# A change to a kernel

A Trainium2 kernel in Tile. Each change is traced through the code before it is run; then its result is given, and at the end why.

## The inputs

From the reference program:

~~~python
D_MODEL = 1024
BATCH = 1
SEQ = 256
DEPTH = 2
HEAD_DIM = 64
ROPE_DIM = HEAD_DIM // 4
ROPE_THETA = 500000.0
NORM_EPS = 1e-6
Q_BLOCK = 128
SCALE = HEAD_DIM ** -0.5
NEG = -1e30
FORCE = 1e9
NSA_HEADS = 5
CMP_BLOCK = 32
CMP_STRIDE = 16
CMP_HIDDEN = 128
SLC_BLOCK = 64
SLC_TOPN = 16
WIN = 512
DSA_HEADS = 5
IDX_HEADS = 8
IDX_DIM = 32
IDX_ROPE_DIM = IDX_DIM // 4
DSA_TOPK_MAX = 256
DIL_PAIRS = ((128, 1), (512, 4), (2048, 16))
DIL_HEADS_PER_GROUP = 2
DIL_HEADS = len(DIL_PAIRS) * DIL_HEADS_PER_GROUP
DIL_KEYS = DIL_PAIRS[0][0] // DIL_PAIRS[0][1] + 1
D_MIX = (NSA_HEADS + DSA_HEADS + DIL_HEADS) * HEAD_DIM
D_FF = 2816
CONV_WIDTH = 3
IN_SPLITS = (
    NSA_HEADS * HEAD_DIM,
    HEAD_DIM, HEAD_DIM,
    HEAD_DIM, HEAD_DIM,
    HEAD_DIM, HEAD_DIM,
    3 * NSA_HEADS,
    DSA_HEADS * HEAD_DIM, HEAD_DIM, HEAD_DIM,
    IDX_HEADS * IDX_DIM, IDX_DIM, IDX_HEADS,
    DIL_HEADS * HEAD_DIM, DIL_HEADS * HEAD_DIM, DIL_HEADS * HEAD_DIM,
)
GDN_CHUNK = 64
def setup_inputs(seed=0):
    out = dict(first_inputs(seed))
    for name, value in second_inputs(seed + 1).items():
        if name != "x":
            out[name + "_2"] = value
    return out
def setup_inputs(seed=0):
    import zlib
    import numpy as np
    out = dict(_drawn_inputs(seed))
    spreads = {}
    factors = {'cmp_pos': 6.229,
     'norm2_g': 3.509,
     'conv_b': 4.936,
     'final_g': 5.023,
     'ada_b_2': 3.641,
     'gdn_norm_2': 26.247,
     'mlstm_i_bias_2': 64.0,
     'mlstm_norm_2': 8.0}
    for name, (base, spread) in spreads.items():
        noise = np.random.default_rng([zlib.crc32(name.encode()), seed]).standard_normal(out[name].shape)
        drawn = base * np.exp(spread * noise) if base else spread * noise
        out[name] = __import__('jax').numpy.asarray(drawn.astype(out[name].dtype))
    for name, factor in factors.items():
        out[name] = (out[name] * factor).astype(out[name].dtype)
    return out
~~~

## The kernel

This version passes the check below. Parts that the changes do not touch are left out, as marked.

~~~python
import math
from contextlib import ExitStack
import ml_dtypes
import numpy as np
import concourse.bass as bass
import concourse.tile as tile
from concourse import mybir
from concourse._compat import with_exitstack
F32 = mybir.dt.float32
F32R = mybir.dt.float32r
BF16 = mybir.dt.bfloat16
AF = mybir.ActivationFunctionType
ALU = mybir.AluOpType
AX = mybir.AxisListType
PSUM = bass.MemoryType.PSUM
P = 128
T = 256
# ... lines 18 to 21 left out
HD = 64
SC = HD ** -0.5
# ... lines 24 to 46 left out
def _const_table():
# ... lines 48 to 57 left out
        same = (p[:, None] - p[None, :]) % r == 0
# ... lines 59 to 94 left out
    first = ("tri", "rc", "rs", "ric", "ris", "cmpm", "sel")
    out = []
    for keys in ([k for k in parts if k not in first], first):
        off, at = {}, 0
# ... lines 99 to 101 left out
        out.append((np.concatenate([parts[k].astype(np.float32) for k in keys], 1), off))
    return out + [masks.astype(ml_dtypes.bfloat16)]
(CONST, COFF), (CONST1, COFF1), MASKS = _const_table()
def _layout(I):
# ... lines 106 to 109 left out
    col = lambda v: c(v.reshape(v.shape[:-1] + (v.shape[-1] // P, P)).swapaxes(-1, -2))
# ... lines 111 to 113 left out
    offs, at = {}, 0
# ... lines 115 to 137 left out
    def down(w):
        s = w.shape[:-2]
# ... lines 140 to 150 left out
    out["adab"] = col(g("ada_b"))
    out["lng"] = col(g("ln_g"))
    out["lnb"] = col(g("ln_b"))
    out["w13"] = up(g("ffn_w13"))
    out["w2"] = down(g("ffn_w2"))
    out["wo2"] = wout(g("w_out").reshape(2, 16, HD, D)[:, MIX2].reshape(2, D, D))
    w = g("w_in")
    gates = np.zeros((2, D, P), w.dtype)
    for r, at in ((0, 1152), (32, 1158), (64, 3474), (96, 3468)):
        gates[:, :, r:r + 6] = w[:, :, at:at + 6]
    fm = np.concatenate([gates, w[:, :, 0:1152], w[:, :, 1548:2060], w[:, :, 2316:3084]], 2)
    out["wf"] = c(fm.reshape(2, KT, P, 10, 2, P).transpose(0, 3, 2, 4, 1, 5).reshape(2, 10, P, 2048))
    for name, at, n in (("wz", 1164, 384), ("wvb", 2060, 256), ("wvc", 3084, 384), ("woc", 3480, 384)):
        out[name] = c(w[:, :, at:at + n].reshape(2, 2, 4, P, n).transpose(0, 1, 3, 2, 4).reshape(2, 2, P, 4 * n))
# ... lines 165 to 172 left out
    out["gnorm"] = c(np.broadcast_to(g("gdn_norm")[:, None, :], (2, P, HD)))
# ... lines 174 to 176 left out
def model(ctx: ExitStack, tc: tile.TileContext, A, plan):
    nc = tc.nc
    V, S, G, E = nc.vector, nc.scalar, nc.gpsimd, nc.tensor
    cp = ctx.enter_context(tc.tile_pool(name="const", bufs=1))
    wp = ctx.enter_context(tc.tile_pool(name="weights", bufs=3))
    sp = ctx.enter_context(tc.tile_pool(name="state", bufs=1))
    tp = ctx.enter_context(tc.tile_pool(name="temps", bufs=3))
    pp = ctx.enter_context(tc.tile_pool(name="psum", bufs=1, space=PSUM))
# ... lines 185 to 189 left out
    early = [wp.tile([P, 1760], F32, tag="wraw", name="wraw", bufs=2)]
# ... lines 191 to 194 left out
    cst = cp.tile([P, CONST.shape[1]], F32, name="cst")
# ... lines 196 to 203 left out
    ident, ones = C("ident"), C("ones")
# ... lines 205 to 207 left out
    tritb = cp.tile([P, P], BF16, name="tritb")
    G.tensor_copy(tritb, C("triT"))
    identb = cp.tile([P, P], BF16, name="identb")
    G.tensor_copy(identb, ident)
    tc.cur_priority = now
    trib = cp.tile([P, P], BF16, name="trib")
    def small(name, shape):
        t = cp.tile([P] + list(shape), F32, name="sm_" + name)
        nc.scalar.dma_start(t, A[name])
        return t
    def bank(tag, n, name):
        return pp.tile([P, 512], F32, tag=tag, name=name, bufs=n)
# ... lines 220 to 241 stand in the diff
        if block[0] == 1:
            return (mm_t, s_t, mm_t, pt_t, s_t, mm_t, s_t, o_t)[wide[0] % 8](name)
        return (mm_t, s_t, mm_t, pt_t, mm_t, s_t, o_t)[wide[0] % 7](name)
    def at_once(steps, ahead=5000, n=1):
        now = tc.cur_priority
        tc.cur_priority = now - ahead
        with ExitStack() as after:
            for j, step in enumerate(steps):
                ins = step()
                if j < n:
                    after.enter_context(tc.issue_after(ins.ins))
        tc.cur_priority = now
    more = [wp]
    cnt = [0]
    turn = [0]
    of = [None]
    z = lambda k: of[0][k]
    on = lambda op: G if z(op) == "G" else V
    def move(op, dst, src):
        if z(op) == "S":
            S.copy(dst, src)
        else:
            on(op).tensor_copy(dst, src)
# ... lines 265 to 276 left out
    def raw_t(shape):
        turn[0] += 1
        return more[(turn[0] - 1) // 2 % len(more)].tile(shape, F32, tag="wraw", name="wraw", bufs=2)
    def wload(ap, n, cuts=None, calm=False, pool=""):
        if early:
            raw = early.pop()
# ... lines 283 to 286 left out
        if (len(more) > 1 or spare[0]) and not calm:
            beside(quota[1])
        cuts = cuts or (n // 2, n // 2)
        out, at = [], 0
        for w in cuts:
            r = raw[:, at:at + w]
            at += w
            cnt[0] += 1
            q, n = (more[1], 2) if len(more) > 1 and cnt[0] % 6 > 3 else (wp, 4)
            h = q.tile([P, w], F32R, tag="wh", name="wh", bufs=n)
            S.copy(h, r)
            lo = q.tile([P, w], F32R, tag="wl", name="wl", bufs=n)
            (G if pool[len(out):len(out) + 1] == "G" else V).tensor_tensor(lo, r, h.bitcast(F32), ALU.subtract)
            out.append((h, lo))
# ... lines 301 to 303 left out
    def split(hi, lo, src):
        S.copy(hi, src)
        V.tensor_tensor(lo, src, hi.bitcast(F32), ALU.subtract)
    def mm3(ps, ah, al, bh, bl, first, last):
        E.matmul(ps, ah, bh, start=first, stop=False)
        E.matmul(ps, ah, bl, start=False, stop=False)
        E.matmul(ps, al, bh, start=False, stop=last)
# ... lines 311 to 314 left out
    def big(j, shape, dt, name):
        return sp.tile(shape, dt, tag=f"big{j}", name=name)
    tpm = [None]
    class Stats:
# ... lines 319 to 330 left out
        def add(self, x, late=0, two=False):
# ... lines 332 to 334 left out
            sq = self.acc[:, 0, :] if k == 0 else cur
            if self.p is not None:
# ... lines 337 to 340 left out
                else:
                    S.mul(xh, x, pk)
# ... lines 343 to 345 left out
            S.activation(sq, x, AF.Square)
            if 0 < k < KT - 1:
                V.tensor_tensor(self.acc[:, 0, :], self.acc[:, 0, :], sq, ALU.add)
# ... lines 349 to 356 left out
            if k == KT - 1:
                self.ps = s_t("stat")
                tc.cur_priority = now + late
                if self.tok:
                    for tt in range(2):
                        ts = slice(tt * P, tt * P + P)
# ... lines 363 to 367 left out
                todo = [(0, self.acc[:, 0, :]), (0, sq)]
                if self.mean:
                    todo[1:1] = [(T, self.acc[:, 1, :]), (T, x)]
                for j, (o, a) in enumerate(todo):
                    E.matmul(self.ps[:, o:o + T], ones, a, start=j == 0, stop=a is sq or a is x, skip_group_check=True)
                tc.cur_priority = now
        def mean_rstd(self):
            m = tp.tile([P, T], F32, tag="mean", name="mean", bufs=1)
            r = tp.tile([P, T], F32, tag="rstd", name="rstd", bufs=1)
            S.activation(r, self.ps[:, T:], AF.Square, scale=1.0 / D)
# ... lines 378 to 380 left out
            S.activation(r, r, AF.Exp, scale=-0.5)
            return m, r
        def rstd(self):
            n = 2 if self.tok else T
            r = tp.tile([P, n], F32, tag="rtok" if self.tok else "rstd", name="rstd", bufs=1)
            S.activation(r, self.ps[:, 0:P:64] if self.tok else self.ps[:, 0:T], AF.Ln, bias=eps6, scale=1.0 / D)
            S.activation(r, r, AF.Exp, scale=-0.5)
# ... lines 388 to 393 left out
    def accumulate(ps, wh, wl, hh, hl, k0, n, last, together=False):
        sl = lambda k: slice(k * P, k * P + P)
        low = lambda k: E.matmul(ps, wl[:, sl(k)], hh[:, k0 + k, :], start=False, stop=last and k == n - 1)
# ... lines 397 to 403 left out
    def fm_cols(pre, ap, name, gets, pool=""):
        out = []
        for c, (wh, wl) in enumerate(wload(ap, 2048, pool=pool)):
            ps = gets[c](name)[:, 0:T + 2]
            accumulate(ps, wh, wl, pre[0], pre[1], 0, KT, True, True)
            out.append(ps)
        return out
    def fm_pair(hh, hl, ap, name, get=None, together=False, pool=""):
        ps = (get or mm_t)(name).rearrange("p (c t) -> p c t", c=2)
        for c, (wh, wl) in enumerate(wload(ap, 2048, pool=pool)):
# ... lines 414 to 419 stand in the diff
            allot(z("share"), 34)
            ffn_in(mp, hh, hl, up, down, conv, r, begin, pre)
            more.pop()
    def ffn_in(mp, hh, hl, up, down, conv, r, begin, pre):
        mh = mp.tile([P, NF, T], F32R, tag="mh", name="mh")
        ml = mp.tile([P, NF, T], F32R, tag="ml", name="ml")
        for f in range(NF):
            first = pre is not None and f < z("npre")
            if first:
# ... lines 429 to 433 left out
            if conv is not None:
# ... lines 435 to 439 left out
                S.activation(y, a, AF.Identity, bias=cw[:, 3:4], scale=cw[:, 2:3])
# ... lines 441 to 444 left out
            elif first:
# ... lines 446 to 452 left out
            m = mp.tile([P, T], F32, tag="md", name="md", bufs=3)
            if first:
# ... lines 455 to 460 left out
        for n in range(KT):
            ps = any_t("down")[:, :T]
            k = 0
            for hf in range(2):
                for wh, wl in wload(down[n, hf], 1408, (768, 640), n > KT - 3):
                    m = wh.shape[1] // P
# ... lines 467 to 472 left out
    def proj_tok(hh, hl, ap, n, l, pool=("", "")):
        ps = [mm_t("pt"), mm_t("pt")]
        k = 0
        for hf in range(2):
            for wh, wl in wload(ap[l, hf], 4 * n, pool=pool[hf]):
                for kk in range(2):
                    s = slice(kk * n, kk * n + n)
                    for tt in range(2):
                        ts = slice(tt * P, tt * P + P)
# ... lines 482 to 484 left out
    def rope(dst, src, h, r, cname):
        a, b = C(cname + "c"), C(cname + "s")
        a = a.rearrange("p (t r) -> p t r", t=2)[:, :, None, :].to_broadcast([P, 2, h, r])
        b = b.rearrange("p (t r) -> p t r", t=2)[:, :, None, :].to_broadcast([P, 2, h, r])
# ... lines 489 to 491 left out
        for tt in range(2):
            V.tensor_tensor(t1[:, tt], src[:, tt], a[:, tt], ALU.mult)
            V.tensor_tensor(t2[:, tt, :, 0:q], src[:, tt, :, q:r], b[:, tt, :, 0:q], ALU.mult)
            V.tensor_tensor(t2[:, tt, :, q:r], src[:, tt, :, 0:q], b[:, tt, :, q:r], ALU.mult)
            V.tensor_tensor(dst[:, tt], t1[:, tt], t2[:, tt], ALU.add)
    def to_T(dst, srcs, scale=None):
        for i in range(0, len(srcs), 2):
            grp = srcs[i:i + 2]
            ps = pt_t("tr")
            w = grp[0].shape[2]
            for j, s in enumerate(grp):
                for tt in range(2):
                    E.transpose(ps[:w, j * T + tt * P:j * T + tt * P + P], s[:, tt, :], ident)
            d = dst[:w, i:i + len(grp), :]
            s = ps[:w, :len(grp) * T].rearrange("p (a t) -> p a t", t=T)
            if scale is None:
# ... lines 508 to 517 stand in the diff
                steps.append(lambda ps=ps: E.matmul(ps.rearrange("p (b s) -> p b s", b=3)[:, 0:3:2, :], identb, trib[:, None, :].to_broadcast([P, 2, P]),
                                                    start=True, stop=False, skip_group_check=True))
            else:
                steps.append(lambda ps=ps: E.matmul(ps, mask[0], mask[1], start=True, stop=False, skip_group_check=True))
        for tt in (1, 0):
            W = P * (tt + 1)
# ... lines 524 to 530 stand in the diff
            c = slice(tt * P, tt * P + P * (tt + 1))
            for j, ps in enumerate(pss):
                V.tensor_reduce(md[:, 0, tt, j:j + 1], ps[:, c], AX.X, ALU.max, negate=True)
                S.activation(p[:, j, c], ps[:, c], AF.Exp, bias=md[:, 0, tt, j:j + 1], accum_out=md[:, 1, tt, j:j + 1])
        return p, md
    def recip(md, n, gate=None):
        c = tpm[0].tile([P, 2, 2], F32, tag="cf", name="cf", bufs=4)
        V.reciprocal(c[:, :, 0:n], md[:, 1, :, 0:n])
# ... lines 539 to 545 stand in the diff
                if block[0] == 1 and z("pc")[2 * j + tt] == "S":
                    S.mul(w, w, c[:, tt, j:j + 1])
                else:
                    V.tensor_scalar(w, w, c[:, tt, j:j + 1], None, ALU.mult)
        pts = tpm[0].tile([P, 768], F32, tag="pts", name="pts", bufs=2 if block[0] == 1 else 1)
        for b in range(2):
            pt = pt_t()
            w = T if b == 0 else P
            for j in range(n):
                for i in range(w // P):
                    src = p[:, j, i * P:i * P + P] if b == 0 else p[:, j, 2 * P:3 * P]
                    E.transpose(pt[:, j * w + i * P:j * w + i * P + P], src, ident)
            nc.any.tensor_copy(pts[:, b * 512:b * 512 + n * w], pt[:, 0:n * w])
        steps = []
# ... lines 560 to 581 stand in the diff
        G.memset(win, 0.0)
        ps = proj_tok(hh, hl, A["wi0"], 440, l, z("w")[0])
        k0 = mp.tile([P, 2, 440], F32, tag="k0", name="k0")
        for tt in range(2):
            S.mul(k0[:, tt, :], ps[tt][:, :440], rt[:, tt:tt + 1])
# ... lines 587 to 591 left out
        S.activation(gate, k0[:, :, 296:312], AF.Exp, scale=-1.0)
        V.tensor_scalar(gate, gate, 1.0, None, ALU.add)
        V.reciprocal(gate, gate)
        gate5 = mp.tile([P, 3, 2, 5], F32, tag="gate5", name="gate5")
        V.tensor_copy(gate5, gate[:, :, 0:15].rearrange("p t (h b) -> p b t h", b=3))
        ik4 = mp.tile([P, 2, 4, 32], F32, tag="ik4", name="ik4")
        G.tensor_copy(ik4, k0[:, :, None, 256:288].to_broadcast([P, 2, 4, 32]))
        iqT = mp.tile([P, 2, T], F32, tag="iqT", name="iqT")
        to_T(iqT, [k0[:, :, 0:128], k0[:, :, 128:256]])
        kvT = mp.tile([P, T], F32, tag="kvT", name="kvT")
        ps = pt_t("tr")
        for tt in range(2):
            E.transpose(ps[:, tt * P:tt * P + P], ik4[:, tt].rearrange("p a d -> p (a d)"), ident)
            E.transpose(ps[:, T + tt * P:T + tt * P + P], k0[:, tt, 312:440], ident)
        ikT = mp.tile([P, T], F32, tag="ikT", name="ikT")
        nc.any.tensor_copy(ikT, ps[:, 0:T])
        nc.any.tensor_copy(kvT, ps[:, T:])
# ... lines 609 to 613 left out
        for b in range(2):
            n = 15
            src = kv[:, b * 16:b * 16 + 240].rearrange("p (n j) -> p j n", j=16)
            for c in range(2):
                r = slice(c * 64, c * 64 + 64)
                V.tensor_tensor(win[r, b * 16:b * 16 + 16, c * 16:c * 16 + n], src[r], cpos[r, b * 16:b * 16 + 16, None].to_broadcast([64, 16, n]), ALU.add)
        hps = o_t("hid")
        w1 = []
        for b in range(2):
# ... lines 623 to 627 left out
            w1.append(t)
        now = tc.cur_priority
        tc.cur_priority = now - 600
        for j in range(31, -1, -1):
            o = j % 4 * 32
            E.matmul(hps[o:o + 32, 0:P], win[:, j, :], w1[j // 16][:, (j % 16) * P:(j % 16) * P + P],
                     start=j >= 28, stop=j < 4, tile_position=(0, o))
# ... lines 635 to 637 left out
        xps = pt_t("hidT")
# ... lines 639 to 645 left out
        S.activation(hy, hy, AF.Exp, scale=-2.0 * math.sqrt(2.0 / math.pi))
# ... lines 647 to 650 left out
        V.tensor_copy(hidT[:, 1, 1:4, :], hidT[:, 1, 0:1, :].to_broadcast([P, 3, 32]))
        w2 = tpm[0].tile([P, 192], F32, tag="cw2", name="cw2", bufs=1)
        nc.scalar.dma_start(w2, A["cw2"][l])
        cps = pt_t("kvc")
        E.matmul(cps[:, 0:16], w2[:, 0:128], hidT[:, 0, 0, 0:16], start=True, stop=True)
        for j in range(2):
            r = slice(j * 64, j * 64 + 64)
            V.tensor_scalar(kcd[r, j, :], cps[r, 0:16], SC, None, ALU.mult)
        cps = pt_t("kvc")
        E.matmul(cps[:, 0:64], hidT[:, 1].rearrange("p a n -> p (a n)"), w2[:, 128:192], start=True, stop=True)
        for j in range(4):
            r = slice(j * 32, j * 32 + 32)
            nc.any.tensor_copy(vcd[r, j, :], cps[r, 0:64])
        tc.cur_priority += z("x") - mb[0]
        mb[0] = z("x")
        selb = mp.tile([P, 384], BF16, tag="selb", name="selb")
        for tt in (0, 1):
            W = P * (tt + 1)
            acc = mp.tile([P, W], F32, tag=f"iacc{tt}", name="iacc")
            pss = [t("ix")[:, 0:2 * W].rearrange("p (h w) -> p h w", w=W) for t in (o_t, s_t, s_t, s_t)]
            at_once([lambda i=i, j=j: E.matmul(pss[j][:, i, :], iqT[j * 32:j * 32 + 32, i, tt * P:tt * P + P], ikT[j * 32:j * 32 + 32, 0:W],
                                               start=True, stop=True, skip_group_check=True, tile_position=(j * 32, 0))
                     for i in range(2) for j in (3, 2, 1, 0)])
            for j, ps in enumerate(pss):
                rl = tpm[0].tile([P, 2, W], F32, tag="rl", name="rl", bufs=2)
                S.activation(rl, ps, AF.Relu)
                for i in range(2):
                    h = i * 4 + j
                    if h == 0:
                        if tt:
                            V.tensor_scalar(acc[:, 0:P], rl[:, 0, 0:P], wix[:, tt, 0:1], None, ALU.mult)
                        V.scalar_tensor_tensor(acc[:, tt * P:W], rl[:, 0, tt * P:W], wix[:, tt, 0:1], C("tri"), ALU.mult, ALU.add)
# ... lines 683 to 689 left out
            V.scalar_tensor_tensor(selb[:, tt * P:tt * P + W], acc, -2e30, later[:, T - W:T], ALU.is_gt, ALU.add)
# ... lines 691 to 693 left out
        ps = proj_tok(hh, hl, A["wi1"], 512, l, z("w")[1])
        k1 = mp.tile([P, 2, 512], F32, tag="k1", name="k1")
        for tt in range(2):
            S.mul(k1[:, tt, :], ps[tt], rt[:, tt:tt + 1])
        v = k1.rearrange("p t (h d) -> p t h d", d=HD)[:, :, :, 0:16]
        rope(v, v, 8, 16, "r")
# ... lines 700 to 708 stand in the diff
        k2 = mp.tile([P, 2, 512], F32, tag="k2", name="k2")
        for tt in range(2):
# ... lines 711 to 722 stand in the diff
        spare[0] = adaw
        allot(z("share"), 6)
        tc.cur_priority += z("n") - mb[0]
        mb[0] = z("n")
        om = mp.tile([P, 5, T], F32, tag="om", name="om")
        cps = s_t("sc")[:, 0:160].rearrange("p (t h n) -> p t h n", t=2, h=5)
# ... lines 729 to 735 stand in the diff
        mx = mp.tile([P, 2, 5], F32, tag="cmx", name="cmx")
        b16 = lambda: mx[:, :, :, None].to_broadcast([P, 2, 5, 16])
        V.tensor_reduce(mx, sc, AX.X, ALU.max)
        V.tensor_scalar(mx, mx, -1e29, None, ALU.max)
        V.tensor_tensor(sc, sc, b16(), ALU.subtract)
        S.activation(sc, sc, AF.Exp)
        V.tensor_reduce(mx, sc, AX.X, ALU.add)
# ... lines 743 to 769 stand in the diff
        for i in range(2):
            o = o_t()[:, 0:T]
            nsa(i, 2, o)
            keep(i, o)
        o = o_t()[:, 0:T]
        nsa(2, 1, o)
        nc.any.tensor_copy(om[0:64, 4, :], o[0:64])
        tc.cur_priority += z("d") - mb[0]
        mb[0] = z("d")
        for j in (3, 4):
            ps = proj_tok(hh, hl, A[f"wi{j}"], 384, l, z("w")[j])
            cq = mp.tile([P, 2, 384], F32, tag="k0" if j == 3 else "k1", name="cq")
            for tt in range(2):
                S.mul(cq[:, tt, :], ps[tt][:, :384], rt[:, tt:tt + 1])
            v = cq.rearrange("p t (h d) -> p t h d", d=HD)[:, :, :, 0:16]
            rope(v, v, 6, 16, "r")
            if j == 3:
                cqT = mp.tile([P, 3, T], F32, tag="aqT", name="cqT")
# ... lines 788 to 795 stand in the diff
            o = o_t()[:, 0:T]
            dsa(i, 2, o)
            keep(2 + i, o)
        o = o_t()[:, 0:T]
        dsa(2, 1, o)
        nc.any.tensor_copy(om[64:128, 4, :], o[0:64])
        tc.cur_priority += z("e") - mb[0]
        mb[0] = z("e")
        ps = proj_tok(hh, hl, A["wi5"], 384, l, z("w")[5])
        cv = mp.tile([P, 2, 384], F32, tag="cv", name="cv")
        for tt in range(2):
# ... lines 807 to 813 stand in the diff
        mn = mp.tile([P, 4], F32, tag="dmn", name="dmn")
        gl = lambda a: a.rearrange("p g x -> p x g")
        bm = lambda: mn[:, None, :].to_broadcast([P, 3, 4])
        V.tensor_reduce(mn, gl(ma[:, 0]), AX.X, ALU.min)
        e = mp.tile([P, 3, 4], F32, tag="de", name="de")
# ... lines 819 to 826 left out
        def dil(g):
            o = o_t()[:, 0:T]
            apply_p(pm[g][0], e[:, g, :].rearrange("p (t h) -> p t h", t=2), 2,
                    lambda j, b: cv[:, b, (2 * g + j) * HD:(2 * g + j + 1) * HD], o, True, True)
            return o[:, None, :]
        for g in range(3):
            outs.append((5 + g, 1, lambda g=g: dil(g)))
        return outs
    def mix_out(outs, wo, consume, hs=None):
        hh, hl = hs or new_h()
        for k, n, src in outs:
            if callable(src):
                src = src()
            split(hh[:, k:k + n, :], hl[:, k:k + n, :], src)
        acc = [mm_t("wo") for _ in range(3)] + [s_t("wo")]
        def part(n, k0, k1, w):
            wh, wl = w
            ps = acc[n // 2][:, (n % 2) * T:(n % 2) * T + T]
            for k in range(k0, k1):
                s = slice((k - k0) * P, (k - k0) * P + P) if hs else slice(k * P, k * P + P)
                E.matmul(ps, wh[:, s], hh[:, k, :], start=k == 0 and n % 2 == 0, stop=False, skip_group_check=True)
                E.matmul(ps, wh[:, s], hl[:, k, :], start=False, stop=False, skip_group_check=True)
                E.matmul(ps, wl[:, s], hh[:, k, :], start=False, stop=k == KT - 1, skip_group_check=True)
            if k1 == KT:
# ... lines 851 to 867 left out
    class Modulation:
        def __init__(self, layers):
# ... lines 870 to 872 left out
            self.first = self.todo[0] if self.todo else None
# ... lines 874 to 882 left out
        def step(self):
            l, j = self.todo.pop(0)
            if not self.ready and not self.loaded and (l, j) == self.first:
# ... lines 886 to 888 left out
            self.loaded.append((l, j, w))
# ... lines 890 to 893 left out
        def add(self):
            l, j, w = self.loaded.pop(0)
# ... lines 896 to 915 left out
    def affine(mod, s, g, b):
        t = tp.tile([P, 4, KT], F32, tag="aff", name="aff", bufs=2)
# ... lines 918 to 920 left out
        if mod is not None:
            sh = mod[:, s * 24:s * 24 + 8]
            sc = mod[:, s * 24 + 8:s * 24 + 16]
# ... lines 924 to 930 left out
    def norm_h(m, r, aff, last=False):
# ... lines 932 to 971 left out
    def token_mix(mp, l, hh, hl, pre):
# ... lines 973 to 979 left out
        def sigmoid(dst, src):
            S.activation(dst, src, AF.Exp, scale=-1.0)
            S.activation(dst, dst, AF.Ln, bias=1.0)
            S.activation(dst, dst, AF.Exp, scale=-1.0)
        def conv_silu(ps, cw, dst=None):
            y = tpm[0].tile([P, T], F32, tag="y4", name="y4")
            S.activation(y, ps, AF.Identity, scale=cw[:, 3:4])
# ... lines 987 to 990 left out
            dst = th if dst is None else dst
            V.tensor_tensor(dst, th, y, ALU.mult)
            return dst
# ... lines 994 to 1016 left out
        gy = tpm[0].tile([P, T], F32, tag="y4", name="gy")
        S.activation(gy, g0, AF.Identity, bias=sb[:, 0:1], scale=sg)
        ge = mp.tile([P, T], F32, tag="r1", name="ge")
        S.activation(ge, gy, AF.Abs)
        S.activation(ge, ge, AF.Exp, scale=-1.0)
        S.activation(ge, ge, AF.Ln, bias=1.0)
        gs = tpm[0].tile([P, T], F32, tag="y4", name="gs")
# ... lines 1024 to 1033 left out
        for tt in range(2):
            ps = pt_t("tm")
            E.transpose(ps[:, 0:128], r1[:, tt * P:tt * P + P], ident)
            E.transpose(ps[:, 128:160], r2[96:128, tt * P:tt * P + P], ident[96:128, 96:128], )
# ... lines 1038 to 1040 left out
        V.tensor_tensor(gbi[:, 0], tm[:, :, 32:38], tm[:, :, 0:6], ALU.subtract)
        V.tensor_copy(gbi[:, 1], tm[:, :, 128:134])
        V.tensor_scalar(gbi[:, 2], tm[:, :, 96:102], -1.0, None, ALU.mult)
        V.tensor_tensor(gbi[:, 3], tm[:, :, 64:70], tm[:, :, 96:102], ALU.add)
        S.activation(gbi[:, 3], gbi[:, 3], AF.Exp, scale=-1.0)
# ... lines 1046 to 1056 stand in the diff
            return dd
        qk = mp.tile([P, 3, 2, T], F32, tag="qk", name="qk")
        f = [ypre[:, j, :] for j in range(3)]
        for j in range(2, 5):
            f += list(pair(j, {"x": x_t, "o": o_t, "s": s_t}.get(z("pfb")[j - 1])))
        ln = mp.tile([P, 2, 2, 6], F32, tag="ln", name="ln")
        for c in range(2):
            ps = pt_t("l2")
            for i in range(3):
                t = conv_silu(f[3 * c + i], gcv[:, 3 * c + i, :], qk[:, i, c, :])
                sq = tpm[0].tile([P, T], F32, tag="y4", name="sq4")
                S.activation(sq, t, AF.Square)
                for tt in range(2):
                    o = i * P + tt * 64
                    E.matmul(ps[:, o:o + 64], sq[:, tt * P:tt * P + P], C("ones2")[:, 32:96], start=True, stop=True)
            sums = ps[:, 0:384].rearrange("p (i t n) -> p t i n", i=3, t=2)[:, :, :, 0:64:32]
            S.activation(ln[:, c].rearrange("p t (i a) -> p t i a", a=2), sums, AF.Ln, bias=(eps64, eps6)[c], scale=(64.0, 1.0)[c])
        q2 = mp.tile([P, 2, 6], F32, tag="q2", name="q2")
        S.activation(q2, ln[:, 0], AF.Exp, scale=-1.0)
        kn = mp.tile([P, 2, 6], F32, tag="kn", name="kn")
        S.activation(kn, ln[:, 1], AF.Exp, scale=0.5)
        V.tensor_tensor(gbi[:, 0], gbi[:, 0], ln[:, 1], ALU.subtract)
        V_ = mp.tile([P, 2, 384], F32, tag="vgd", name="vgd")
        for i in range(3):
            t = conv_silu(f[6 + i], gcv[:, 6 + i, :])
            ps = pt_t("vt")
            for tt in range(2):
                E.transpose(ps[:, tt * P:tt * P + P], t[:, tt * P:tt * P + P], ident)
            V.tensor_tensor(V_[:, :, i * P:i * P + P].rearrange("p t (a d) -> p t a d", d=HD),
                            ps[:, 0:256].rearrange("p (t a d) -> p t a d", t=2, a=2),
                            kn[:, :, 2 * i:2 * i + 2, None].to_broadcast([P, 2, 2, HD]), ALU.mult)
        pab = [big(j, [P, 3, 2, 384], F32, "pa") for j in range(2)]
        pa = lambda h: pab[h // 3][:, h % 3]
        half = [slice(0, 64), slice(64, 128)]
        for i in range(3):
# ... lines 1092 to 1098 stand in the diff
                    c = slice(0, T) if t0 == 0 else slice(T, 384)
                    V.tensor_tensor(pa(2 * i + a)[:, :, c], pss[a], dd[a][:, None, c].to_broadcast([P, 2, w]), ALU.mult)
        hd = lambda x: x.rearrange("p (h d) -> p h d", d=HD)
        now = tc.cur_priority
        def aside(key):
            if z(key) is not None:
                tc.cur_priority = now + z(key)
        aside("bs")
        ps = proj_tok(hh, hl, A["woc"], 384, l, z("woc"))
        so = mp.tile([P, 2, 384], F32, tag="so", name="so")
        for tt in range(2):
            sigmoid(so[:, tt, :], ps[tt][:, 0:384])
        aside("bm")
        qb = mp.tile([P, 2, T], F32, tag="qb", name="qb")
        kb = mp.tile([P, 2, T], F32, tag="kb", name="kb")
        for i, t in enumerate(pair(5)):
            nc.any.tensor_copy(qb[:, i, :], t)
        for i, t in enumerate(pair(6)):
            nc.any.tensor_scalar_mul(kb[:, i, :], t, SC)
        ps = proj_tok(hh, hl, A["wvb"], 256, l, z("wvb"))
        vb = mp.tile([P, 2, 256], F32, tag="vb", name="vb")
        for tt in range(2):
# ... lines 1121 to 1127 stand in the diff
        f = []
        for j in range(7, 10):
            f += list(pair(j))
        qc = mp.tile([P, 6, T], F32, tag="qk", name="qc")
        for i in range(6):
            conv_silu(f[i], mcv[:, i, :], qc[:, i, :])
        va = mp.tile([P, 2, 6, 65], F32, tag="va", name="va")
        G.memset(va[:, :, :, 64:65], 1.0)
        ps = proj_tok(hh, hl, A["wvc"], 384, l, z("wvc"))
        for tt in range(2):
            nc.any.tensor_copy(va[:, tt, :, 0:64], hd(ps[tt][:, 0:384]))
# ... lines 1139 to 1145 stand in the diff
            for a in range(2):
                h = 2 * i + a
                dd = decay(lambda t0: gbi[:, 2, t0, h:h + 1], lambda j: gbi[:, 1, j, h:h + 1], o_t)
                V.scalar_tensor_tensor(pm[:, h, :], pss[a], SC, dd, ALU.mult, ALU.mult)
        aside("bo")
        for tt in range(2):
            o = (o_t, s_t)[tt]("mo")
            for h in range(6):
                hs = slice(h * 65, h * 65 + 65)
                for j in range(tt + 1):
                    lt = pm[:, h, tt * P:tt * P + P] if j == 0 else pm[:, h, 256:384]
                    E.matmul(o[:, hs], lt, va[:, j, h, :], start=j == 0, stop=j == tt)
# ... lines 1158 to 1163 left out
            V.tensor_tensor(hd(x), ov[:, :, 0:64], r[:, :, None].to_broadcast([P, 6, HD]), ALU.mult)
# ... lines 1165 to 1167 left out
            V.tensor_scalar(mu, mu, 1.0 / HD, None, ALU.mult)
            V.tensor_tensor(hd(x), hd(x), mu[:, :, None].to_broadcast([P, 6, HD]), ALU.subtract)
            sq = mp.tile([P, 384], F32, tag="msq", name="msq")
            S.activation(sq, x, AF.Square)
            V.tensor_reduce(r, hd(sq), AX.X, ALU.add)
            S.activation(r, r, AF.Ln, bias=eps6, scale=1.0 / HD)
            S.activation(r, r, AF.Exp, scale=-0.5)
            V.tensor_tensor(hd(x), hd(x), r[:, :, None].to_broadcast([P, 6, HD]), ALU.mult)
            on("mn").tensor_tensor(mixc[:, tt, :], x, mnorm, ALU.mult)
        aside("bz")
        ps = proj_tok(hh, hl, A["wz"], 384, l, z("wz"))
        zs = mp.tile([P, 2, 384], F32, tag="zs", name="zs")
        for tt in range(2):
            sigmoid(zs[:, tt, :], ps[tt][:, 0:384])
            V.tensor_tensor(zs[:, tt, :], zs[:, tt, :], ps[tt][:, 0:384], ALU.mult)
            on("gn").tensor_tensor(hd(zs[:, tt, :]), hd(zs[:, tt, :]), gnorm[:, None, :].to_broadcast([P, 6, HD]), ALU.mult)
# ... lines 1184 to 1186 left out
        at = lambda h, j: pa(h)[:, 1, (0 if j == 0 else 256):(128 if j == 0 else 384)]
        aT = mp.tile([P, 12, 32], F32, tag="aT", name="aT")
        for j in range(2):
            for b in range(4):
                r = slice(b * 32, b * 32 + 32)
                for g in range(2):
                    nc.any.tensor_copy(aT[r, 6 * g:6 * g + 6].rearrange("p (h j) n -> p h j n", j=2)[:, :, j, :], pab[g][r, :, 1, j * 256 + b * 32:j * 256 + b * 32 + 32])
        bc = lambda n, w: C(n)[:, None, :].to_broadcast([P, 12, w])
# ... lines 1195 to 1201 left out
        for i in range(15, 0, -1):
            V.stream_shuffle(bq[:, :, i:], u16[:, :, i:], [i] * 16 + [16 + i] * 16)
            V.tensor_tensor(bq[:, :, i:], bq[:, :, i:], a16[:, :, i:i + 1].to_broadcast([P, 12, 16 - i]), ALU.mult)
# ... lines 1205 to 1211 left out
        blk = [(slice(b * 32, b * 32 + 32), (b * 32, b * 32)) for b in range(4)]
        ym = mp.tile([P, 12, 32], F32, tag="ym", name="ym")
        py = fl(x_t("py"))
        for i in range(12):
            for r, tpn in blk:
                E.matmul(py[r, i, :], aT[r, i, :], xx[r, 0, i, :], start=True, stop=True, tile_position=tpn)
        V.tensor_tensor(ym, py, bc("lev16", 32), ALU.mult)
        py = fl(x_t("py"))
        for i in range(12):
            for r, tpn in blk:
                E.matmul(py[r, i, :], xx[r, 1, i, :], ym[r, i, :], start=True, stop=True, tile_position=tpn)
# ... lines 1223 to 1225 left out
        for a in range(2):
            lo, hi = slice(a * 64, a * 64 + 32), slice(a * 64 + 32, a * 64 + 64)
            V.tensor_copy(tt64[lo, :, 0:32], xx[lo, 1])
            V.tensor_copy(tt64[hi, :, 32:64], xx[hi, 1])
        py = fl(x_t("py"))
        for i in range(12):
            for a in range(2):
                lo, hi = slice(a * 64, a * 64 + 32), slice(a * 64 + 32, a * 64 + 64)
                E.matmul(py[hi, i, :], at(i // 2, i % 2)[lo, hi], xx[lo, 0, i, :], start=True, stop=True, tile_position=(a * 64, a * 64 + 32))
        for a in range(2):
            hi = slice(a * 64 + 32, a * 64 + 64)
            V.tensor_scalar(ym[hi], py[hi], -1.0, None, ALU.mult)
        py = fl(x_t("py"))
        for i in range(12):
            for a in range(2):
                lo, hi = slice(a * 64, a * 64 + 32), slice(a * 64 + 32, a * 64 + 64)
                E.matmul(py[lo, i, :], ym[hi, i, :], xx[hi, 1, i, :], start=True, stop=True, tile_position=(a * 64 + 32, a * 64))
        for a in range(2):
            lo = slice(a * 64, a * 64 + 32)
# ... lines 1245 to 1248 left out
        for b in range(4):
# ... lines 1250 to 1254 left out
            else:
                ps = x_t("aw")
                for m in range(1 - j, 1 + a):
                    for h in range(6):
                        hs = slice(h * 64, h * 64 + 64)
                        if m == 0:
                            lt, rh, tpn = pa(h)[:, 1, P + a * 64:P + a * 64 + 64], w_[:, 0, hs], (0, a * 64)
                        else:
                            lt, rh, tpn = at(h, j)[0:64, 64:128], w_[0:64, j, hs], (0, 64)
# ... lines 1264 to 1271 left out
        for tt in range(2):
            o = (x_t, o_t)[tt]("go")
            for h in range(6):
                hs = slice(h * 64, h * 64 + 64)
                for j in range(tt + 1):
                    lt = pa(h)[:, 0, tt * P:tt * P + P] if j == 0 else pa(h)[:, 0, 256:384]
                    E.matmul(o[:, hs], lt, w_[:, j, hs], start=j == 0, stop=j == tt)
            sq = mp.tile([P, 384], F32, tag="gsq", name="gsq")
# ... lines 1280 to 1285 left out
            S.activation(r, r, AF.Exp, scale=-0.5)
            V.tensor_tensor(hd(sq), hd(o[:, 0:384]), r[:, :, None].to_broadcast([P, 6, HD]), ALU.mult)
            on("ga").tensor_tensor(mixa[:, tt, :], sq, zs[:, tt, :], ALU.mult)
        tc.cur_priority = now
        def turn(m, i):
            ps = pt_t("mt")
            w = 2 if i == 0 else 1
            for j in range(w):
                for tt in range(2):
                    E.transpose(ps[:, j * T + tt * P:j * T + tt * P + P], m[:, tt, (i + j) * P:(i + j + 1) * P], ident)
# ... lines 1296 to 1306 left out
        aff, mean = before(i + 1)
        return Stats(mean, aff=aff)
# ... lines 1309 to 1313 left out
    def load(name, pat, shape, pool=None):
        t = (pool or cp).tile(shape, F32, name="c_" + name)
# ... lines 1316 to 1322 left out
    mix2c = [load("gcv", "l p f j -> p l f j", [P, 2, 9, 4]), load("mcv", "l p f j -> p l f j", [P, 2, 6, 4]),
             load("gb", "l p j -> p l j", [P, 2, 2]), load("gnorm", "l p d -> p l d", [P, 2, HD]),
# ... lines 1325 to 1328 left out
    one = ExitStack()
# ... lines 1330 to 1337 left out
    c1 = one.enter_context(tc.tile_pool(name="const1", bufs=1))
    cst1[0] = c1.tile([P, CONST1.shape[1]], F32, name="cst1")
# ... lines 1340 to 1351 left out
    dilb = masks[:, 0:9 * P].rearrange("p (g s) -> p g s", g=3)
    later, negb = masks[:, 9 * P:11 * P], masks[:, 12 * P:]
# ... lines 1354 to 1357 left out
    for i, (kind, l) in enumerate(plan):
        of[0] = SETTINGS[i]
        if kind not in ("mix1", "ffn1") and block[0] == 1:
            one.close()
            phase.close()
            own[0] = ctx.enter_context(tc.tile_pool(name="psum2", bufs=1, space=PSUM))
            block[0] = 2
        if kind == "mix1":
            cur = st[0] or cur_stats(False, n1g[:, l], True)
# ... lines 1367 to 1373 stand in the diff
                beside(quota[0])
                ada[0].finish()
                spare[0] = None
                hs = [big(j, [P, KT, T], F32R, "mixh") for j in range(2)]
# ... lines 1378 to 1382 left out
        else:
            if st[0] is None:
# ... lines 1385 to 1398 left out
            else:
                with tc.tile_pool(name="tok", bufs=1) as mp, tc.tile_pool(name="tokt", bufs=3) as tpm[0], tc.tile_pool(name="kdiag2", bufs=1) as kdp:
# ... lines 1401 to 1404 left out
    if block[0] == 1:
        one.close()
        phase.close()
    kind, l = plan[-1]
    if kind not in ("mix1", "ffn1"):
# ... lines 1410 to 1413 left out
        norm_h(*st[0].mean_rstd(), fin, last=True)
# ... lines 1415 to 1418 left out
def kernel(**inputs):
# ... lines 1420 to 1423 left out
    A = {k: nc.dram_tensor(k, v.shape, mybir.dt.from_np(v.dtype), kind="ExternalInput").ap() for k, v in arrays.items()}
# ... lines 1425 to 1430 left out
~~~

## The check

Each version is built for the chip and then run in the instruction-level simulator with its race detector on. The run must end, and the outputs must be finite and agree with the reference within bounds. A version can fail by a data race, a semaphore race, a deadlock, NaN or inf, wrong values, a read of memory that it has not written, or a refusal by the build. The simulator fills memory that was never written with NaN and refuses most reads of bytes that still belong to an earlier tile. Tile gives a tile its slot at its first write; tiles of one tag take their slots in the order in which the code first writes them, while other ready work may be reordered; a deadlock over slots is found when the kernel is built.

## Change 1, to the kernel above

~~~diff
--- before.py
+++ after.py
@@ -220,22 +220,27 @@
     block = [1]
     phase = ExitStack()
     own = [phase.enter_context(tc.tile_pool(name="psum1", bufs=1, space=PSUM))]
-    turns = [0]
-    def from_own(tag, name):
-        return own[0].tile([P, 512], F32, tag=tag, name=name, bufs=1)
+    halves = []
     def mm_t(name="mm"):
         return bank("mm", 3, name)
+    def pair_t(name):
+        if block[0] == 1:
+            return [s_t(name), s_t(name)]
+        halves.clear()
+        t = own[0].tile([P, 2, 512], F32, tag="s", name=name, bufs=1)
+        return [t[:, 0, :], t[:, 1, :]]
     def s_t(name="s"):
-        turns[0] += 1
-        if block[0] == 1 and turns[0] % 3 == 0:
-            return from_own("s3", name)
-        return bank("s", 2, name)
+        if block[0] == 1:
+            return own[0].tile([P, 512], F32, tag="s", name=name, bufs=3)
+        if not halves:
+            halves.extend(pair_t(name))
+        return halves.pop()
     def pt_t(name="pt"):
         return bank("pt", 1, name)
     def o_t(name="o"):
         return bank("o", 1, name)
     def x_t(name="x"):
-        return from_own("x", name)
+        return own[0].tile([P, 512], F32, tag="x", name=name, bufs=1)
     wide = [0]
     def any_t(name):
         wide[0] += 1
@@ -414,6 +419,7 @@
             accumulate(ps[:, c, :], wh, wl, hh, hl, 0, KT, True, together)
         return ps
     def ffn(hh, hl, up, down, conv, r, begin, pre=None):
+        halves.clear()
         with tc.tile_pool(name="mid", bufs=1) as mp:
             more.append(mp)
             turn[0] = cnt[0] = 0
@@ -508,10 +514,10 @@
                 nc.any.tensor_copy(d, s)
             else:
                 nc.any.tensor_scalar_mul(d, s, scale)
-    def scores(q, k, n, mask):
+    def scores(q, ks, n, mask):
         p = tpm[0].tile([P, 2, 384], F32, tag="p", name="p", bufs=4 if block[0] == 1 else 2)
         md = tpm[0].tile([P, 2, 2, 2], F32, tag="md", name="md", bufs=6)
-        pss = [s_t()[:, 0:384] for _ in range(n)]
+        pss = [ps[:, 0:384] for ps in (pair_t("s") if n == 2 else [s_t()])]
         steps = []
         for ps in pss[::-1]:
             if mask is None:
@@ -524,7 +530,7 @@
             for j, ps in enumerate(pss):
                 r = slice(j * 64, j * 64 + 64)
                 steps.append(lambda tt=tt, W=W, j=j, ps=ps, r=r: E.matmul(
-                    ps[:, tt * P:tt * P + W], q[r, tt * P:tt * P + P], k[r, 0:W], start=False, stop=tt == 0,
+                    ps[:, tt * P:tt * P + W], q[r, tt * P:tt * P + P], ks[j][r, 0:W], start=False, stop=tt == 0,
                     skip_group_check=True, tile_position=(j * 64, 0)))
         at_once(steps, n=n)
         for tt in (1, 0):
@@ -539,7 +545,7 @@
         if gate is not None:
             V.tensor_tensor(c[:, :, 0:n], c[:, :, 0:n], gate, ALU.mult)
         return c
-    def apply_p(p, c, n, vs, o, first, last, more=[]):
+    def apply_p(p, c, n, vs, o, first, last, more=[], one=False):
         for j in range(n):
             for tt in range(2):
                 w = p[:, j, tt * P:tt * P + P * (tt + 1)]
@@ -560,22 +566,11 @@
         for b in (1, 0):
             w = T if b == 0 else P
             for j in range(n):
-                steps.append(lambda b=b, w=w, j=j: E.matmul(
-                    o[j * 64:j * 64 + 64, T - w:T], vs(j, b), pts[:, b * 512 + j * w:b * 512 + j * w + w],
-                    start=first and b == 1, stop=last and b == 0, skip_group_check=True, tile_position=(0, j * 64)))
-        at_once(steps + more, 3000)
-    def to_kT(dst, lo, hi, scale):
-        ps = pt_t("kd")
-        for tt in range(2):
-            s = slice(tt * P, tt * P + P)
-            E.transpose(ps[:lo.shape[2], s], lo[:, tt, :], ident)
-            if hi is not None:
-                E.transpose(ps[:, T + tt * P:T + tt * P + P], hi[:, tt, :], ident)
-        if hi is None:
-            nc.any.tensor_scalar_mul(dst, ps[:, 0:T], scale)
-        else:
-            V.tensor_scalar(dst[0:64], ps[0:64, 0:T], scale, None, ALU.mult)
-            S.mul(dst[64:128], ps[64:128, T:2 * T], scale)
+                at = 0 if one else j * 64
+                steps.append(lambda b=b, w=w, j=j, at=at: E.matmul(
+                    o[at:at + 64, T - w:T], vs(j, b), pts[:, b * 512 + j * w:b * 512 + j * w + w],
+                    start=first and b == 1 and (j == 0 or not one), stop=last and b == 0, skip_group_check=True, tile_position=(0, at)))
+        at_once(steps[:n] + more + steps[n:], 3000)
     def hybrid(mp, l, hh, hl, rt, kcd, vcd, pcd):
         mb = [0]
         win = mp.tile([P, 32, 32], F32, tag="cv", name="win")
@@ -700,9 +695,13 @@
         q1T = mp.tile([P, 3, T], F32, tag="q1T", name="q1T")
         to_T(q1T, [k1[:, :, 0:128], k1[:, :, 128:256], k1[:, :, 256:384]])
         ksT, kwT, bkT = (mp.tile([P, T], F32, tag=n, name=n) for n in ("ksT", "kwT", "bkT"))
-        to_kT(ksT, k1[:, :, 320:448], k1[:, :, 256:384], SC)
-        to_kT(kwT, k1[:, :, 384:512], k1[:, :, 320:448], SC)
-        to_kT(bkT, k1[:, :, 448:512], k1[:, :, 384:512], SC)
+        lo, hi = slice(0, 64), slice(64, 128)
+        ps = pt_t("kd")
+        for tt in range(2):
+            E.transpose(ps[:, tt * P:tt * P + P], k1[:, tt, 384:512], ident)
+        for dst, src, first in ((ksT, q1T[:, 2, :], hi), (kwT, ps[:, 0:T], lo), (bkT, ps[:, 0:T], hi)):
+            V.tensor_scalar(dst[first], src[first], SC, None, ALU.mult)
+            S.mul(dst[lo if first is hi else hi], src[first], SC)
         tc.cur_priority += z("b") - mb[0]
         mb[0] = z("b")
         ps = proj_tok(hh, hl, A["wi2"], 512, l, z("w")[2])
@@ -711,12 +710,13 @@
             S.mul(k2[:, tt, :], ps[tt], rt[:, tt:tt + 1])
         aqT = mp.tile([P, 3, T], F32, tag="aqT", name="aqT")
         to_T(aqT, [k2[:, :, 0:128], k2[:, :, 128:256]])
-        to_T(aqT[:, 2:3], [k2[:, :, 256:320]])
+        to_T(aqT[:, 2:3], [k2[:, :, 256:384]])
         v = k2[:, :, 0:320].rearrange("p t (h d) -> p t h d", d=HD)[:, :, :, 0:16]
         rope(v, v, 5, 16, "r")
         arT = mp.tile([P, 3, T], F32, tag="arT", name="arT")
         to_T(arT, [k2[:, :, 0:128], k2[:, :, 128:256]])
-        to_T(arT[:, 2:3], [k2[:, :, 256:320]])
+        to_T(arT[:, 2:3], [k2[:, :, 256:384]])
+        V.tensor_copy(arT[64:128, 2, :], arT[0:64, 2, :])
         def adaw(shape):
             turn[0] += 1
             return big(turn[0] % 2, shape, F32, "adaw")
@@ -729,7 +729,7 @@
         for tt in range(2):
             for h in (0, 2):
                 E.matmul(cps[:, tt, h:h + 2, :], aqT[:, h // 2, tt * P:tt * P + P], kcd, start=True, stop=True)
-            E.matmul(cps[:, tt, 4, :], aqT[0:64, 2, tt * P:tt * P + P], kcd[0:64, 0, :], start=True, stop=True)
+            E.matmul(cps[:, tt, 4, :], aqT[:, 2, tt * P:tt * P + P], kcd[:, 0, :], start=True, stop=True)
         sc = mp.tile([P, 2, 5, 16], F32, tag="csc", name="csc")
         cm4 = C("cmpm").rearrange("p (t n) -> p t n", t=2)
         V.tensor_tensor(sc, cps, cm4[:, :, None, :].to_broadcast([P, 2, 5, 16]), ALU.add)
@@ -743,27 +743,31 @@
         V.tensor_scalar(mx, mx, 1e-30, None, ALU.max)
         V.reciprocal(mx, mx)
         V.tensor_tensor(mx, mx, gate5[:, 0], ALU.mult)
-        V.tensor_tensor(pcd[:, :, :, 0:16], sc, b16(), ALU.mult)
+        V.tensor_tensor(pcd[:, :, 0:5, 0:16], sc, b16(), ALU.mult)
         ptp = pt_t("cpt")
         for tt in range(2):
             E.transpose(ptp[:, tt * P:tt * P + P], pcd[:, tt, 0:4, :].rearrange("p h n -> p (h n)"), ident)
-            E.transpose(ptp[0:32, T + tt * P:T + tt * P + P], pcd[:, tt, 4, :], ident)
+            E.transpose(ptp[:, T + tt * P:T + tt * P + P], pcd[:, tt, 4:8, :].rearrange("p h n -> p (h n)"), ident)
         pts = mp.tile([P, 2, T], F32, tag="cpts", name="cpts")
-        V.tensor_copy(pts[:, 0, :], ptp[:, 0:T])
-        V.tensor_copy(pts[0:32, 1, :], ptp[0:32, T:2 * T])
+        V.tensor_copy(pts, ptp.rearrange("p (a t) -> p a t", a=2))
         def nsa(i, n, o):
             comp = []
             for a in range(n):
                 h = 2 * i + a
-                lt, rh = (vcd[:, h, :], pts[:, 0, :]) if h < 4 else (vcd[0:32, 0, :], pts[0:32, 1, :])
+                lt, rh = vcd[:, h % 4, :], pts[:, h // 4, :]
                 comp.append(lambda a=a, lt=lt, rh=rh: E.matmul(o[a * 64:a * 64 + 64, :], lt, rh, start=False, stop=False,
                                                                skip_group_check=True, tile_position=(0, a * 64)))
+            if n == 1:
+                p, md = scores(arT[:, i, :], [ksT, kwT], 2, None)
+                c = recip(md, 2, gate5[:, 1:3, :, 2 * i].rearrange("p b t -> p t b"))
+                apply_p(p, c, 2, lambda j, b: k2[:, b, 384 + j * HD:448 + j * HD], o, True, True, comp, one=True)
+                return
             for br, k, vcol in ((1, ksT, 384), (2, kwT, 448)):
-                p, md = scores(arT[:, i, :], k, n, None)
+                p, md = scores(arT[:, i, :], [k, k], n, None)
                 c = recip(md, n, gate5[:, br, :, 2 * i:2 * i + n])
                 apply_p(p, c, n, lambda j, b: k2[:, b, vcol:vcol + HD], o, br == 1, br == 2, comp if br == 1 else [])
         def dsa(i, n, o):
-            p, md = scores(q1T[:, i, :], bkT, n, (negb, selb))
+            p, md = scores(q1T[:, i, :], [bkT, bkT], n, (negb, selb))
             apply_p(p, recip(md, n), n, lambda j, b: k2[:, b, 320:384], o, True, True)
         def keep(k, o):
             nc.any.tensor_copy(om[:, k, :], o)
@@ -788,8 +792,7 @@
                 to_T(cqT, [cq[:, :, a * P:a * P + P] for a in range(3)])
             else:
                 ckT = mp.tile([P, 3, T], F32, tag="ckT", name="ckT")
-                for a in range(3):
-                    to_kT(ckT[:, a], cq[:, :, a * P:a * P + P], None, SC)
+                to_T(ckT, [cq[:, :, a * P:a * P + P] for a in range(3)], SC)
         tc.cur_priority += z("s") - mb[0]
         mb[0] = z("s")
         for i in range(2):
@@ -807,7 +810,7 @@
             S.mul(cv[:, tt, :], ps[tt][:, :384], rt[:, tt:tt + 1])
         pm = []
         for g in range(3):
-            pm.append(scores(cqT[:, g, :], ckT[:, g], 2, (identb, dilb[:, g])))
+            pm.append(scores(cqT[:, g, :], [ckT[:, g]] * 2, 2, (identb, dilb[:, g])))
         ma = mp.tile([P, 2, 3, 4], F32, tag="dma", name="dma")
         for g in range(3):
             V.tensor_copy(ma[:, :, g, :], pm[g][1].rearrange("p a t h -> p a (t h)"))
@@ -1046,11 +1049,9 @@
         def decay(col, bias, get):
             ps = get("dec")
             for c, t0 in ((0, 0), (1, 1), (2, 1)):
-                d = c != 1
-                o = ps[:, c * P:c * P + P]
-                E.matmul(o, col(t0).to_broadcast([P, P]), ident, start=True, stop=not d, is_transpose=True, skip_group_check=True)
-                if d:
-                    E.matmul(o, identb, tritb, start=False, stop=True, skip_group_check=True)
+                E.matmul(ps[:, c * P:c * P + P], col(t0).to_broadcast([P, P]), ident, start=c == 0, stop=False, is_transpose=True, skip_group_check=True)
+            E.matmul(ps[:, 0:384].rearrange("p (b s) -> p b s", b=3)[:, 0:3:2, :], identb, tritb[:, None, :].to_broadcast([P, 2, P]),
+                     start=False, stop=True, skip_group_check=True)
             dd = mp.tile([P, 384], F32, tag="dec", name="dec", bufs=3)
             S.activation(dd[:, 0:256], ps[:, 0:256], AF.Exp, bias=bias(0))
             S.activation(dd[:, 256:384], ps[:, 256:384], AF.Exp, bias=bias(1))
@@ -1092,7 +1093,7 @@
             dd = [decay(lambda t0: tm[:, t0, h:h + 1], lambda j: gbi[:, 0, j, h:h + 1], (x_t, o_t)[h % 2]) for h in (2 * i, 2 * i + 1)]
             for t0, t1 in ((0, 0), (P, P)):
                 w = T - t1
-                pss = [s_t("sq")[:, 0:2 * w].rearrange("p (c t) -> p c t", c=2) for _ in half]
+                pss = [ps[:, 0:2 * w].rearrange("p (c t) -> p c t", c=2) for ps in pair_t("sq")]
                 at_once([lambda a=a: E.matmul(pss[a], qk[half[a], i, 1, t0:t0 + P], qk[half[a], i, :, t1:T], start=True, stop=True,
                                               tile_position=(a * 64, 0)) for a in (1, 0)])
                 for a in range(2):
@@ -1121,7 +1122,7 @@
             nc.any.tensor_copy(vb[:, tt, :], ps[tt][:, 0:256])
         for i in range(2):
             o = o_t()[:, 0:T]
-            p, md = scores(qb[:, i, :], kb[:, i, :], 2, None)
+            p, md = scores(qb[:, i, :], [kb[:, i, :]] * 2, 2, None)
             apply_p(p, recip(md, 2), 2, lambda j, b: vb[:, b, (2 * i + j) * HD:(2 * i + j + 1) * HD], o, True, True)
             nc.any.tensor_copy(om[:, i, :], o)
         aside("bi")
@@ -1139,7 +1140,7 @@
         aside("bp")
         pm = mp.tile([P, 6, 384], F32, tag="pm", name="pm")
         for i in range(3):
-            pss = [s_t("sm")[:, 0:384] for _ in half]
+            pss = [ps[:, 0:384] for ps in pair_t("sm")]
             at_once([lambda a=a, t0=t0, c=c: E.matmul(pss[a][:, c], qc[half[a], 3 + i, t0:t0 + P], qc[half[a], i, t0:T], start=True, stop=True,
                                                       tile_position=(a * 64, 0), skip_group_check=True)
                      for t0, c in ((0, slice(0, T)), (P, slice(T, 384))) for a in (1, 0)])
@@ -1367,7 +1368,7 @@
             rt = cur.rstd()
             with tc.tile_pool(name="hyb", bufs=1) as mp, tc.tile_pool(name="hybt", bufs=3) as tpm[0], tc.tile_pool(name="kdiag", bufs=1) as kdp:
                 zs = {}
-                for nm, shape in (("kcd", [P, 2, 16]), ("vcd", [P, 4, 64]), ("pcd", [P, 2, 5, 32])):
+                for nm, shape in (("kcd", [P, 2, 16]), ("vcd", [P, 4, 64]), ("pcd", [P, 2, 8, 32])):
                     zs[nm] = kdp.tile(shape, F32, name=nm)
                     G.memset(zs[nm], 0.0)
                 mix = hybrid(mp, l, cur.hh, cur.hl, rt, **zs)
~~~

### Trace

**1. The hunks in order.**
- Bank getters: tag "s" leaves pool `pp` for `own[0]`. In block 1 it has 3 buffers of `[P, 512]`. In block 2 it has 1 buffer of `[P, 2, 512]`, cut into `halves`. `pair_t` is new; `from_own` and `turns` go.
- `ffn` starts with `halves.clear()`.
- `scores` takes `ks`, one key tile per j, and gets its banks from `pair_t`.
- `apply_p` gains `one`, and `more` moves to after the first n steps. `to_kT` goes.
- `ksT`, `kwT`, `bkT` are built from `q1T[:, 2]` and one bank "kd".
- `aqT[:, 2]` and `arT[:, 2]` are filled on 128 rows; `arT[64:128, 2]` is copied from the low half.
- The head-4 product, `pcd` (8 heads) and `pts` become full height; `nsa` merges both branches when n is 1.
- `ckT` goes through `to_T`.
- `decay` starts once and adds one masked matmul.
- The "sq" and "sm" sites use `pair_t`.
- `pcd` is allocated as `[P, 2, 8, 32]`.

**2. PSUM space.** `pp` holds mm 3, pt 1, o 1: 5 banks. Block 1 adds s 3, giving 8; printed hybrid code calls no `x_t`. Block 2, after `phase.close()`, adds s 1 × 2 banks and x 1, giving 8. A half is 512 fp32 = 2 KiB, one bank, so a `start` in one half leaves the other's bits alone. The limit of 8 banks is met exactly.

**3. Can the halves hang?** In block 2 the first `s_t` makes tile X and pops X[1], the second pops X[0], the third makes tile Y. Y's first write waits for every access to X. A cycle needs an access to X that depends on Y.
- `f += list(pair(j, ...))` may hold one "s" half; `conv_silu` drains it. Those loops take only `pt_t`, and the "sq" `pair_t` comes later in code.
- "sq": three i, two t0, one pair each; the `V.tensor_tensor` into `pa` drains each pair before the next. `dd` is in x and o banks. No dependence runs backward.
- `scores` in block 2: pair, exp, drained; the output is in `o_t`.
- "sm" pair, then "mo": X[1]; then `s_t("wo")`: X[0]; then `s_t("stat")`: a new Y. The stat matmuls read x for k = 7, which comes from `acc[3]` in X. Reading X does not need Y.
- `ffn`: the stat tile may be X and, after the clear, the next s tile is Y. Y waits for the reads of stat in `mean_rstd`, which do not read Y. The stat matmuls read x and sums of squares, not Y. The caller's lines are partly left out, but this dependence does not rest on them.

Can a cleared half be reused after a new tile exists? `pair_t` clears before it makes one, and `s_t` extends an empty list only. Stale halves are unreachable.

**4. Block 1's three banks.** The index scores take `(o_t, s_t, s_t, s_t)`: three s buffers, all drained in the j loop. `scores` takes two, "sc" one. That fits three.

**5. `ksT`, `kwT`, `bkT`.** The removed calls put columns 320:384, 384:448 and 448:512 in both halves. `q1T[:, 2, :]` is the transpose of 256:384, so rows 64:128 are 320:384, and the tuple says `hi`: right. "kd" is the transpose of 384:512: rows 0:64 are kw (`lo`), rows 64:128 are bk (`hi`): right. V writes `dst[first]`, S the other half, both scaled by SC; `q1T` itself is unscaled. V and S both read bank "kd"; it is one tile, so same-bank accesses are serialized. One input each, so the two-quadrant hang does not apply.

**6. Full-height head 4.** `k2[:, :, 256:384]` brings columns 320:384 into rows 64:128 of `aqT[:, 2]`. These meet `kcd[64:128, 0, :]`, which only `G.memset(zs[nm], 0.0)` writes, because `kcd[r, j, :]` fills row half j for index j. Finite times zero adds nothing.
`pcd[:, tt, 4:8]` is 4 × 32 = 128 columns; heads 5 to 7 are memset zeros and `pcd[:, :, 0:5, 0:16]` writes head 4. After transposition rows 0:32 hold head 4 and the rest zeros. `vcd[:, 0, :]` is nonzero only in rows 0:32. `ptp` is written on all 128 rows and 512 columns before the whole-tile copy. No unwritten bytes are read.

**7. `nsa(2, 1, o)`.** h = 4, `lt = vcd[:, 0]`, `rh = pts[:, 1]`. `scores` uses j = 0: `arT[0:64, 2]` with `ksT[0:64]`; j = 1: `arT[64:128, 2]` with `kwT[64:128]`. The upper rows come from the added `V.tensor_copy` after the second `to_T`; Tile orders it. The gate `gate5[:, 1:3, :, 4]` is (b, t), rearranged to (t, b), matching `c[:, tt, j]`. Values are at 384 + 64j: 384 for ks, 448 for kw, as the two branches had.

**8. `apply_p` with its starts.** One case, in issue order:
- b = 1, j = 0: start, columns 128:256 of rows 0:64; bits of the bank in quadrants 0 and 1 cleared, these set.
- b = 1, j = 1: adds on 128:256.
- comp: columns 0:256; overwrites 0:128 (bits clear), adds on 128:256.
- b = 0, j = 0 and 1: add on 0:256.

The sum is complete. `issue_after` on step 0 holds the rest behind the start. With n = 2 each j starts its own quadrants; comp for a = 1 overlaps j = 1's start in columns 128:256, so the write order ties them. `stop` on j = 0 before j = 1 has no effect on hardware (the Trainium skill's PSUM page), and the group check is skipped.

**9. `decay`.** c = 0 starts and clears the bank; c = 1 and c = 2 have `start=False`. Their columns 128:256 and 256:384 are then clear, so they overwrite. The PSUM page of the Trainium skill says an fp32 transpose sets its bits, so the bf16 mask matmul adds on blocks 0 and 2, the selection `0:3:2`. Same form as the `trib` matmul in `scores`, with `tritb` kept.
Could c = 1 be issued before c = 0? They write one bank of one tile, so Tile keeps them in traced order, though there is no `issue_after`. c = 1 ahead would add onto set bits. All three wait for the same tile slot. `tm` is filled tt = 0 first and `gbi[:, 2]` by one instruction, so column 0 is never the late one; code order gives c = 0 priority. Nothing printed makes c = 1 ready first, either.

**10. Rest.** `to_T(ckT, ..., SC)` handles groups of 2 and 1 with w = 128: same contents as before. `pcd` grows by 768 bytes per partition; the total cannot be formed. No printed line still calls `to_kT` or `from_own`.

**11. Weighing.** No fault follows from the printed lines. The riskiest new access is the start-less transpose of c = 1 and c = 2 in `decay`; it is closed by `start=c == 0` being traced first into the same bank of one tile. Next is a slot cycle on the two-bank "s" tile in left-out `ffn` and `token_mix` lines. The forecast is a pass, with a hang over slots as the main alternative.

Verdict before the run: it passes the check (chance of passing: 77 in 100).

### Result

The version passed the check. It also gave the right result on a Trainium2 chip.

## Why change 1 passed

A near version deadlocked:

~~~text
DeadlockException: Deadlock detected!
Tile aff_16560 (needed by I-16561, InstTensorScalarPtr from kernel.py::920) is waiting for a slot of tag 'aff' (without tag= or offset=, a tile's tag is its name) of pool 'temps' (bufs=2); all of that tag's slots are held by aff_12321, aff_14214.
Tile sq_11050 (needed by I-11051, InstMatmult from kernel.py::1096) is waiting for a slot of tag 's' of pool 'psum2' (bufs=1); all of that tag's slots are held by stat_10466.
Tile dec_11094 (needed by I-11095, InstMatmult from kernel.py::1051) is waiting for a slot of tag 'o' of pool 'psum' (bufs=1); all of that tag's slots are held by dec_11068.
[cut]
~~~

From that version to this one:

~~~diff
--- before.py
+++ after.py
@@ -227,4 +227,5 @@
         if block[0] == 1:
             return [s_t(name), s_t(name)]
+        halves.clear()
         t = own[0].tile([P, 2, 512], F32, tag="s", name=name, bufs=1)
         return [t[:, 0, :], t[:, 1, :]]
@@ -570,5 +571,5 @@
                     o[at:at + 64, T - w:T], vs(j, b), pts[:, b * 512 + j * w:b * 512 + j * w + w],
                     start=first and b == 1 and (j == 0 or not one), stop=last and b == 0, skip_group_check=True, tile_position=(0, at)))
-        at_once(steps[:1] + more + steps[1:], 3000)
+        at_once(steps[:n] + more + steps[n:], 3000)
     def hybrid(mp, l, hh, hl, rt, kcd, vcd, pcd):
         mb = [0]
@@ -1049,5 +1050,5 @@
             ps = get("dec")
             for c, t0 in ((0, 0), (1, 1), (2, 1)):
-                E.matmul(ps[:, c * P:c * P + P], col(t0).to_broadcast([P, P]), ident, start=True, stop=c == 1, is_transpose=True, skip_group_check=True)
+                E.matmul(ps[:, c * P:c * P + P], col(t0).to_broadcast([P, P]), ident, start=c == 0, stop=False, is_transpose=True, skip_group_check=True)
             E.matmul(ps[:, 0:384].rearrange("p (b s) -> p b s", b=3)[:, 0:3:2, :], identb, tritb[:, None, :].to_broadcast([P, 2, P]),
                      start=False, stop=True, skip_group_check=True)
~~~

The tightest place is tag "s" in block 2: one slot, handed out as two halves. `s_t` pops one half for "stat" and leaves the other in `halves`. `pair_t("sq")` then needs a new tile, whose first write must wait until every access to the stat tile is over. In `pair_t`, `halves.clear()` drops the leftover half, so no later `s_t` can write into the old tile. Once the stat reads end, the slot is free.

The near version lacks that line. Its message says `sq_11050` waits for tag 's' of pool 'psum2' (bufs=1), held by `stat_10466`. A later `s_t` there, likely `(o_t, s_t)[tt]("mo")`, pops the stale half of the stat tile. That use comes after the sq work it depends on, so the slot never frees. That the build finds such a deadlock is given with the check; that a slot is released only after all accesses to its tile is how Tile works. The message shows the wait and the tile that holds the slot.

The near version's other two differences point to wrong values (not run: the build stopped first). By the PSUM page, a second `start=True` in one bank clears bits, so the mask would overwrite block 0 in `decay`. With `steps[:1]`, the start of j = 1 would discard comp's sum.

The trace in hindsight. Step 3 decided it: "`pair_t` clears before it makes one" is the line whose absence deadlocked the near version. Step 11 ranks the `decay` transpose above this slot cycle, though the near message names only slots.

Two false statements. Step 3 says "`dd` is in x and o banks": `dd` is an SBUF tile of `mp`, and only the `ps` it is computed from is in those banks; the slot argument does not change. Step 1 says "gets its banks from `pair_t`". That holds for n = 2; for n = 1 `scores` calls `[s_t()]`, as `dsa(2, 1, o)` does. The counts of 8 banks and 768 bytes recount correctly.

Step 9 rests partly on a guess: the lines that fill `tm` are left out. The result settles that the built order gave right values, and that the left-out `ffn` and `token_mix` lines hold no slot cycle.

To carry over. When one single-slot tile is handed out in halves from a list, check that every path making a new tile first drops the leftover half; a later pop of a stale half keeps the old tile's slot held behind work that waits for it.
